# A change to a kernel

A Trainium2 kernel in raw Bass. Each change is traced through the code before it is run; then its result is given, and at the end why.

## The inputs

From the reference program:

~~~python
D_MODEL = 1024
BATCH = 1
SEQ = 1024
DEPTH = 1
DEC_BATCH = 8
DEC_SEQ = 1
PAST_LEN = 8192
PAGE_SIZE = 128
NSA_HEADS = 8
NSA_KV_HEADS = 2
NSA_HPG = NSA_HEADS // NSA_KV_HEADS
HEAD_DIM = 64
NSA_WIDTH = NSA_HEADS * HEAD_DIM
CMP_BLOCK = 32
CMP_STRIDE = 16
CMP_HID = 256
SEL_BLOCK = 64
SEL_TOPN = 16
WINDOW = 512
Q_BLOCK = 64
MLSTM_HEADS = 4
MLSTM_DK = 128
MLSTM_DV = 128
MLSTM_WIDTH = MLSTM_HEADS * MLSTM_DV
MLSTM_CHUNK = 64
FFN_HIDDEN = ((8 * D_MODEL + 3 * 256 - 1) // (3 * 256)) * 256
REL_BUCKETS = 32
REL_MAX_DIST = 1024
N_KV_GROUPS = 6
OFF_QA = 0
OFF_KVA = OFF_QA + NSA_WIDTH
OFF_GA = OFF_KVA + N_KV_GROUPS * NSA_KV_HEADS * HEAD_DIM
OFF_QB = OFF_GA + 3 * NSA_HEADS
OFF_KB = OFF_QB + MLSTM_HEADS * MLSTM_DK
OFF_VB = OFF_KB + MLSTM_HEADS * MLSTM_DK
OFF_IFB = OFF_VB + MLSTM_WIDTH
OFF_OB = OFF_IFB + 2 * MLSTM_HEADS
OFF_MG = OFF_OB + MLSTM_WIDTH
N_IN = OFF_MG + 2 * D_MODEL
NEG = -1e30
BIG = 1e9
EPS = 1e-6
~~~

The reference program's inputs, by name, type and shape:

~~~text
x_prompt: float32 [1, 1024, 1024]
x_sample: float32 [8, 1, 1024]
c_prompt: float32 [1, 1024]
c_sample: float32 [8, 1024]
cache_nsa_kv: float32 [1, 640, 128, 4, 2, 64]
cache_nsa_win: float32 [1, 8, 512, 2, 2, 64]
state_mlstm_C: float32 [1, 8, 4, 128, 128]
state_mlstm_n: float32 [1, 8, 4, 128]
state_mlstm_m: float32 [1, 8, 4]
page_table: int32 [8, 64]
rel_bias: float32 [32, 8]
w_ada: float32 [1, 1024, 6144]
b_ada: float32 [1, 6144]
norm_mix_g: float32 [1, 1024]
norm_ffn_g: float32 [1, 1024]
w_in: float32 [1, 1024, 5408]
mlstm_gate_b: float32 [1, 8]
cmp_pe: float32 [1, 2, 32, 64]
cmp_w1: float32 [1, 2, 32, 64, 256]
cmp_w2: float32 [1, 2, 256, 64]
mlstm_norm_g: float32 [1, 512]
w_branch_a: float32 [1, 512, 1024]
w_branch_b: float32 [1, 512, 1024]
w_out: float32 [1, 1024, 1024]
w_ffn_in: float32 [1, 1024, 5632]
w_ffn_out: float32 [1, 2816, 1024]
w_ada_final: float32 [1024, 2048]
b_ada_final: float32 [2048]
norm_final_g: float32 [1024]
~~~

## The kernel

This version passes the check below. Parts that the changes do not touch are left out, as marked.

~~~python
from contextlib import ExitStack
import numpy as np
import concourse.bass as bass
from concourse import mybir
F32 = mybir.dt.float32
F32R = mybir.dt.float32r
I32 = mybir.dt.int32
U32 = mybir.dt.uint32
ALU = mybir.AluOpType
ACT = mybir.ActivationFunctionType
AX = mybir.AxisListType
P = 128
D = 1024
T = 1024
B = 8
# ... lines 16 to 18 left out
GT = TT // 3
NG = 3
H = 8
G = 2
HD = 64
PAST = 8192
# ... lines 25 to 27 left out
STRIDE = 16
NPIECE = PAST // STRIDE
# ... lines 30 to 35 left out
MH = 4
MD = 128
FF = 2816
NBUCKET = 32
# ... lines 40 to 47 left out
NEG = -1e30
FLOOR = -1e20
EPS = 1e-6
BUCKET_START = [*range(16), 16, 21, 27, 35, 46, 59, 77, 99, 128, 166, 216, 280, 363, 470, 609, 790]
NREV = 8320
NFWD = 1152
# ... lines 54 to 56 left out
class Chain:
    def __init__(self, eng, sem, base=0):
        self.eng, self.sem, self.base, self.n, self.per = eng, sem, base, 0, None
    def start(self, i, per):
        self.i, self.per, self.n = i, per, 0
    def step(self, ins):
        ins.then_inc(self.sem, 1)
        self.n += 1
    def link(self, ins):
        self.step(ins)
        if self.per is None:
            self.eng.wait_ge(self.sem, self.base + self.n)
        else:
            self.eng.wait_ge(self.sem, self.i * self.per + self.base + self.n)
    def done(self):
        assert self.per == self.n, (self.per, self.n)
class Core:
    def __init__(self, nc, ins, outs):
        self.nc, self.i, self.o = nc, ins, outs
        self.ctx = ExitStack()
        self.stage_sems = []
    def sem(self, name, start=0):
        s = self.nc.alloc_semaphore(name=name)
        if start:
            self.nc.gpsimd.sem_inc(s, start)
        self.stage_sems.append(s)
        return s
# ... lines 84 to 89 left out
    def sb(self, name, shape, dt=F32, ctx=None):
        return (ctx or self.ctx).enter_context(self.nc.sbuf_tensor(name, shape, dt))
    def ps(self, name, shape):
        return self.ctx.enter_context(self.nc.psum_tensor(name, shape, F32))
    def dram(self, name, shape, dt=F32):
        return self.nc.dram_tensor(name, shape, dt).ap()
def shared_buffers(k):
    k.bank = [k.ps(f"bank{n}", [P, 512]) for n in range(8)]
    k.ident = k.sb("ident", [P, P])
    k.ones = k.sb("ones", [P, P])
    k.vecT = k.sb("vecT", [P, NVEC])
    k.modT = k.sb("modT", [P, 64, 9])
    k.modA = k.sb("modA", [P, 3, DK, 9])
    k.bias_cmp = k.sb("bias_cmp", [64, 512])
    k.bias_win = k.sb("bias_win", [64, 512])
# ... lines 105 to 107 left out
    k.biasfwd_d = k.dram("biasfwd_d", (H, NFWD))
    k.biasrev_d = k.dram("biasrev_d", (B * H, NREV))
# ... lines 110 to 116 left out
def cache_compress(k):
# ... lines 118 to 120 left out
    HP = NPIECE // 2
# ... lines 122 to 136 left out
    s_wa, s_ad, s_ads, s_adT, s_mod, s_modA = (k.sem(f"s_c_{x}") for x in ("wa", "ad", "ads", "adT", "mod", "modA"))
# ... lines 138 to 141 left out
        crow, adas = scratch[0:9, :], scratch[:, 0:512]
# ... lines 143 to 154 left out
        hs = k.sb("chs", [P, 2, G, NPIECE], ctx=ctx)
# ... lines 156 to 244 left out
            def modulation(m):
                pe.wait_ge(s_wa, 16 * (m + 1))
                for half in range(2):
                    for q in range(4):
                        mm = pe.matmul(k.bank[7][32 * q:32 * q + 32, :], cT[:, 4 * half + q, :], wada[:, 4 * half + q, :],
                                       start=(half == 0), stop=(half == 1))
                mm.then_inc(s_ad, 1)
# ... lines 252 to 541 left out
def norm(k, tag, src, n, dst, keep=None, load=None, rest=None):
    nc = k.nc
    shift = (0, 24, 48)[n]
    s_sq, s_sum, s_ms, s_rt, s_rstd = (k.sem(f"{x}_{tag}") for x in ("s_sq", "s_sum", "s_ms", "s_rt", "s_rstd"))
# ... lines 546 to 548 left out
    with ExitStack() as ctx:
        sq = k.sb(f"sq_{tag}", [P, 4, GT], ctx=ctx)
# ... lines 551 to 568 left out
        def squares(eng, g, odd, sem):
            if load is not None:
                eng.wait_ge(s_load[g], 16)
            for c in range(odd, DK, 2):
                f = g * DK + c
                x = src[:, c, GT * g:GT * g + GT]
                if f >= 4:
                    eng.wait_ge(s_sum, f - 3)
                ins = eng.tensor_tensor(sq[:, f % 4, :], x, x, ALU.mult) if odd else eng.activation(sq[:, f % 4, :], x, ACT.Square)
                ins.then_inc(sem, 1)
        @block.scalar
        def _(act):
# ... lines 581 to 583 left out
            def scale(g):
                w = GT if g < NG - 1 else T - GT * (NG - 1)
                for c in range(DK):
                    f = g * DK + c
                    act.wait_ge(s_mul, f + 1)
                    act.activation(dst[:, c, GT * g:GT * g + w], tmp[:, f % 4, 0:w], ACT.Identity, scale=k.modA[:, n, c, 0:1],
                                   bias=k.modT[:, shift + c, 0:1]).then_inc(s_out, 1)
            def scale_round(g):
                w = GT if g < NG - 1 else T - GT * (NG - 1)
                for c in range(DK + 1):
                    f = g * DK + c
                    if c < DK:
                        act.wait_ge(s_mul, f + 1)
                        act.activation(tmp[:, f % 4, 0:w], tmp[:, f % 4, 0:w], ACT.Identity, scale=k.modA[:, n, c, 0:1],
                                       bias=k.modT[:, shift + c, 0:1]).then_inc(s_out, 1)
# ... lines 599 to 603 left out
            if rest is not None:
                scale = scale_round
# ... lines 606 to 675 left out
def mlstm_project(k):
# ... lines 677 to 679 left out
    s_w, s_gb = [k.sem(f"s_mw{j}") for j in range(2)], k.sem("s_gb")
# ... lines 681 to 683 left out
    with ExitStack() as ctx:
# ... lines 685 to 719 left out
        def _(pe):
# ... lines 721 to 732 left out
            def turn(r):
# ... lines 734 to 741 left out
                else:
                    mm = pe.transpose(b[0:m, 0:32], smT[:, tokens(ti)], k.ident[0:32, 0:32])
# ... lines 744 to 757 left out
            pe.matmul(k.bank[0][:, 0:8], k.ones[0:1, :], gb[0:1, :], start=True, stop=True).then_inc(s_gbb, 1)
        @block.scalar
        def _(act):
            def round_w(u):
                act.wait_ge(s_w[u % 2], 16 * (u // 2 + 1) + (16 if u == 12 else 0))
# ... lines 763 to 765 left out
                act.activation(wH[:, u % 2, :, 0:n], w[:, u % 2, :, 0:n], ACT.Copy).then_inc(s_wh, 1)
            round_w(0)
            round_w(1)
            for u in range(NU):
                for g in range(NG):
                    t = slice(GT * g, GT * g + GT)
                    dst = (k.qbT[:, u % 4, t], k.kbT[:, u % 4, t], vT[:, u % 4, t], smT[:, t])[u // 4]
                    act.wait_ge(s_fill, NG * u + g + 1)
                    act.activation(dst, k.bank[(NG * u + g) % 4][0:width(u), 0:GT], ACT.Copy,
                                   scale=float(MD) ** -0.5 if u // 4 == 1 else 1.0).then_inc(s_ev, 1)
# ... lines 776 to 778 left out
        def _(dve):
            def rest_w(u):
                n = width(u)
                dve.wait_ge(s_wh, u + 1)
                dve.tensor_tensor(wL[:, u % 2, :, 0:n], w[:, u % 2, :, 0:n], wH[:, u % 2, :, 0:n], ALU.subtract).then_inc(s_wl, 1)
            def keep(r):
# ... lines 785 to 787 left out
                if kind == 0:
                    dst = k.kb[:, ti, :] if ti < NTI else k.kb_s[:, :]
                elif kind == 1:
                    dst = k.vb[:, ti, :, 0:MD] if ti < NTI else k.vb_s[:, :, 0:MD]
# ... lines 792 to 796 left out
            dve.memset(k.vb[:, :, :, MD:MD + 1], 1.0).then_inc(s_one, 1)
            dve.memset(k.vb_s[:, :, MD:MD + 1], 1.0).then_inc(s_one, 1)
# ... lines 799 to 801 left out
                    for r in range(3):
                        keep(r)
            rest_w(12)
            for r in range(3, 27):
                keep(r)
            dve.wait_ge(s_gbb, 1)
            dve.tensor_copy(gbb[:, :], k.bank[0][:, 0:8]).then_inc(s_gbs, 1)
            dve.wait_ge(s_gbs, 1)
            dve.wait_ge(s_trs, 27)
            dve.tensor_tensor(k.small[:, :, 24:32], k.small[:, :, 24:32], gbb[:, :].unsqueeze(1).to_broadcast([P, NTI, 8]), ALU.add).then_inc(s_add, 1)
# ... lines 812 to 822 stand in the diff
    NC = T // P
    W = MD + 1
    wada_v = k.i["w_ada"][0].rearrange("(k p) n -> p k n", p=P)
    wfin_v = k.i["w_ada_final"].rearrange("(k p) n -> p k n", p=P)
    with ExitStack() as ctx:
        adas = k.sb("madas", [P, 512], ctx=ctx)
        wada = k.sb("mwada", [P, 2, DK, 512], ctx=ctx)
        tab = k.sb("tab", [64, NBUCKET], ctx=ctx)
        rev = k.sb("rev", [64, NREV], ctx=ctx)
        fwd = k.sb("fwd", [H, NFWD], ctx=ctx)
        tri = k.sb("tri", [P, P], ctx=ctx)
        low = k.sb("low", [P, P], ctx=ctx)
        g1 = k.sb("mg1", [P, NC, MH], ctx=ctx)
        g2 = k.sb("mg2", [P, NC, MH], ctx=ctx)
        lf = k.sb("lf", [P, NC, MH], ctx=ctx)
        bc = k.sb("bcum", [P, NC, MH], ctx=ctx)
# ... lines 839 to 868 stand in the diff
            pool.affine_select(out=tri[:, :], in_=tri[:, :], compare_op=ALU.is_ge, fill=0.0, base=0,
# ... lines 870 to 889 stand in the diff
            dve.tensor_scalar(g2[:, :, :], f, 0.0, None, ALU.min).then_inc(s_lf, 1)
            dve.wait_ge(s_e, 2)
            dve.wait_ge(s_lf, 1)
            dve.tensor_tensor(lf[:, :, :], g2[:, :, :], g1[:, :, :], ALU.subtract).then_inc(s_lf, 1)
            dve.wait_ge(s_bc, 1)
# ... lines 895 to 1007 stand in the diff
            pe.wait_ge(s_tri, 4)
            pe.matmul(k.bank[0][:, 0:NC * MH], tri[:, :], lf[:, :, :].rearrange("p c h -> p (c h)"), start=True, stop=True)
            pe.matmul(k.bank[1][:, 0:NC * MH], k.ones[:, :], lf[:, :, :].rearrange("p c h -> p (c h)"), start=True, stop=True).then_inc(s_bc, 1)
            pe.wait_ge(s_lf, 4)
            def modulation(m):
                pe.wait_ge(s_wa[m % 2], 16 * (m // 2 + 1))
                if m:
                    pe.wait_ge(s_mod, m)
                for half in range(2):
                    for q in range(4):
                        mm = pe.matmul(k.bank[7][32 * q:32 * q + 32, :], k.cT[:, 4 * half + q, :], wada[:, m % 2, 4 * half + q, :],
                                       start=(half == 0), stop=(half == 1))
                mm.then_inc(s_ad, 1)
            def modulation_turn(m):
                pe.wait_ge(s_ads, m + 1)
# ... lines 1023 to 1062 stand in the diff
        @block.sync
        def _(sp):
            for m in range(NC):
                if m >= 2:
# ... lines 1067 to 1087 stand in the diff
def mlstm_decode(k):
    nc = k.nc
    W = MD + 1
    BH = B * MH
    s_in, s_chain, s_e, s_bcp, s_bcs, s_km, s_U, s_C = (k.sem(f"s_d_{x}") for x in ("in", "chain", "e", "bcp", "bcs", "km", "U", "C"))
    s_nT, s_h, s_sum, s_rt, s_st, s_nrow = (k.sem(f"s_d_{x}") for x in ("nT", "h", "sum", "rt", "st", "nrow"))
    with ExitStack() as ctx:
        C = k.sb("Cs", [P, BH, W], ctx=ctx)
        n0 = k.sb("n0", [BH, P], ctx=ctx)
        nrow = k.sb("nrow", [BH, P], ctx=ctx)
# ... lines 1098 to 1102 left out
        ein = k.sb("dein", [B, 3, MH], ctx=ctx)
# ... lines 1104 to 1108 left out
        hT = k.sb("dhT", [P, MH, B], ctx=ctx)
# ... lines 1110 to 1113 left out
        i_, f = k.small_s[:, 24:28], k.small_s[:, 28:32]
        @block.sync
        def _(sp):
            sp.dma_start(m0[:, :], k.i["state_mlstm_m"][0]).then_inc(s_in, 16)
            sp.dma_start(n0[:, :], k.i["state_mlstm_n"][0].rearrange("b h d -> (b h) d")).then_inc(s_in, 16)
            sp.dma_start(C[:, :, 0:MD], k.i["state_mlstm_C"][0].rearrange("b h d e -> d (b h) e")).then_inc(s_in, 16)
            sp.wait_ge(s_C, 2 + len(groups))
            sp.dma_start(k.o["C_sample"][0].rearrange("b h d e -> d (b h) e"), C[:, :, 0:MD]).then_inc(s_st, 16)
            sp.wait_ge(s_chain, 4)
            sp.dma_start(k.o["m_sample"][0], mm_[:, :]).then_inc(s_st, 16)
            sp.wait_ge(s_nrow, 1)
            sp.dma_start(k.o["n_sample"][0].rearrange("b h d -> (b h) d"), nrow[:, :]).then_inc(s_st, 16)
            sp.wait_ge(s_st, 48)
        @block.vector
        def _(dve):
            ch = Chain(dve, s_chain)
            ch.link(dve.scalar_tensor_tensor(out=g1[:, :], in0=f, scalar=-1.0, in1=f, op0=ALU.mult, op1=ALU.max))
            dve.wait_ge(s_e, 2)
            dve.wait_ge(s_in, 48)
            ch.link(dve.scalar_tensor_tensor(out=g2[:, :], in0=f, scalar=0.0, in1=g1[:, :], op0=ALU.min, op1=ALU.subtract))
            ch.link(dve.tensor_tensor(g2[:, :], g2[:, :], m0[:, :], ALU.add))
            ch.link(dve.tensor_tensor(mm_[:, :], g2[:, :], i_, ALU.max))
            ch.link(dve.tensor_tensor(ein[:, 0], g2[:, :], mm_[:, :], ALU.subtract))
            ch.link(dve.tensor_scalar(ein[:, 1], mm_[:, :], -1.0, None, ALU.mult))
            ch.link(dve.tensor_tensor(ein[:, 2], i_, mm_[:, :], ALU.subtract))
            dve.wait_ge(s_e, 3)
            ch.link(dve.tensor_tensor(dg[:, :, :, :], k.ident[0:B, 0:B].unsqueeze(1).unsqueeze(3).to_broadcast([B, 2, B, MH]),
                                      ein[:, 0:2].unsqueeze(2).to_broadcast([B, 2, B, MH]), ALU.mult))
            ch.link(dve.tensor_tensor(kws[:, :].rearrange("b (h d) -> b h d", h=MH), k.kb_s[:, :].rearrange("b (h d) -> b h d", h=MH),
                                      ein[:, 2].unsqueeze(2).to_broadcast([B, MH, MD]), ALU.mult))
            for b in range(B):
                dve.tensor_scalar(km[:, b, :], kws[:, :], k.ident[0:B, b:b + 1], None, ALU.mult).then_inc(s_km, 1)
# ... lines 1146 to 1148 left out
            dve.tensor_copy(C[:, :, MD:W], k.bank[6][:, 0:BH].unsqueeze(2)).then_inc(s_C, 1)
            dve.wait_ge(s_bcs, 1)
            dve.wait_ge(s_C, 1)
            dve.tensor_tensor(C[:, :, :], C[:, :, :], wb[:, 0].unsqueeze(2).to_broadcast([P, BH, W]), ALU.mult).then_inc(s_C, 1)
            dve.wait_ge(s_C, 2)
            for n, (a, w) in enumerate(groups):
                dve.wait_ge(s_U, n + 1)
                dve.tensor_tensor(C[:, a:a + w, :], C[:, a:a + w, :],
                                  k.bank[n % 6][:, 0:w * W].rearrange("p (n e) -> p n e", n=w), ALU.add).then_inc(s_C, 1)
            dve.wait_ge(s_C, 2 + len(groups))
# ... lines 1159 to 1161 left out
            den = k.bank[1][:, 0:BH].rearrange("p (h b) -> p h b", h=MH)
# ... lines 1163 to 1173 left out
            dve.wait_ge(s_rt, 1)
# ... lines 1175 to 1180 left out
        def _(act):
            act.wait_ge(s_chain, 1)
            act.activation(g1[:, :], g1[:, :], ACT.Exp, scale=-1.0).then_inc(s_e, 1)
# ... lines 1184 to 1216 left out
def nsa_project(k):
# ... lines 1218 to 1220 left out
    s_w, s_wh, s_wl = [k.sem(f"s_n_w{j}") for j in range(2)], k.sem("s_n_wh"), k.sem("s_n_wl")
    s_fill, s_ev, s_tr, s_trs, s_out = (k.sem(f"s_n_{x}") for x in ("fill", "ev", "tr", "trs", "out"))
    s_gate, s_qs, s_u = k.sem("s_n_gate"), k.sem("s_n_qs"), [k.sem(f"s_n_u{g}") for g in range(NG)]
    with ExitStack() as ctx:
# ... lines 1225 to 1294 left out
        def _(act):
# ... lines 1296 to 1303 left out
            for u in range(NU):
                for g in range(NG):
                    t = slice(GT * g, GT * g + GT)
                    act.wait_ge(s_fill, NG * u + g + 1)
                    act.activation(k.qT[:, u, t] if u < 4 else kvT[:, u - 4, t], k.bank[(NG * u + g) % 4][:, 0:GT], ACT.Copy,
                                   scale=float(HD) ** -0.5 if u < 4 else 1.0).then_inc(s_ev, 1)
# ... lines 1310 to 1327 left out
def prompt_compress(k):
# ... lines 1329 to 1334 left out
    s_q0, s_qp, s_pt, s_gt, s_st, s_sig = (k.sem(f"s_ds_{x}") for x in ("q0", "qp", "pt", "gt", "st", "sig"))
    s_const, s_sc, s_ch, s_nm, s_exp, s_p, s_imp = (k.sem(f"s_ds_{x}") for x in ("const", "sc", "ch", "nm", "exp", "p", "imp"))
# ... lines 1337 to 1346 left out
        mx = k.sb("dsmx", [64, 1], ctx=ctx)
# ... lines 1348 to 1361 left out
        S = k.sb("dsS", [64, NPIECE], ctx=ctx)
# ... lines 1363 to 1523 left out
def prompt_attention(k):
# ... lines 1525 to 1531 left out
    SW = T + 5 * P + 64
    SLOTS = 3
# ... lines 1534 to 1557 left out
        last = (ns + nw) // P
# ... lines 1559 to 1580 left out
        S = k.sb("Sp", [P, SLOTS, G, SW], ctx=ctx)
        PT = k.sb("PTp", [P, 2, 14, G, P], ctx=ctx)
        mxp = k.sb("mxp", [P, 2, G, 3, 2], ctx=ctx)
        mx = k.sb("mxr", [P, 2, G, 3], ctx=ctx)
# ... lines 1585 to 1643 left out
            def scores(u, c):
                ti, j = units[u]
                n = first_chunk[u] + c
                if u == 0:
                    pe.wait_ge(s_mz, 1)
                if n >= 2:
                    pe.wait_ge(s_add, chunk_adds[n - 1])
                for kind, lo, w, at in chunks(ti)[c]:
                    for g in range(G):
                        half = slice(HD * g, HD * g + HD)
                        src = {"sel": k.ksT, "cmp": k.kcpT}.get(kind, k.kwT)
                        a = lo + (P * max(ti - 4, 0) if kind in ("far", "win") else 0)
                        mm = pe.matmul(k.bank[2 * (n % 2) + g][:, at:at + w], k.qT[half, j, P * ti:P * ti + P], src[half, a:a + w],
                                       start=True, stop=True)
                mm.then_inc(s_sc, 1)
# ... lines 1659 to 1677 left out
            def products(u):
                ti, j = units[u]
                ns, nw, nn = keys(ti)
                pe.wait_ge(s_pta, by_act(first_fill[u + 1]))
                pe.wait_ge(s_ptd, by_dve(first_fill[u + 1]))
                if u:
                    pe.wait_ge(s_om, u)
                n = (ns + nw) // P + 1
                for t in range(n):
                    br, first, last = (1, 0, ti) if t <= ti else (2, ti + 1, n - 2) if t < n - 1 else (0, t, t)
                    for g in range(G):
                        d = slice(HD * g, HD * g + HD)
                        if t <= ti:
                            v, w = k.kv[:, t, 384 + HD * g:384 + HD * g + HD], P
                        elif t < n - 1:
                            v, w = k.kv[:, max(ti - 4, 0) + t - (ti + 1), 640 + HD * g:640 + HD * g + HD], P
                        else:
                            v, w = k.vcp[0:nn, d], nn
                        mm = pe.matmul(k.bank[7][d, P * br:P * br + P], v, PT[0:w, u % 2, t, g, :], start=(t == first), stop=(t == last))
                mm.then_inc(s_pv, 1)
# ... lines 1698 to 1762 left out
            def bounds(u):
                dve.wait_ge(s_add, adds[u + 1])
                dve.tensor_reduce(mx[:, u % 2], mxp[:, u % 2, :, :, 0:2 if units[u][0] >= 4 else 1], AX.X, ALU.max).then_inc(s_nmr, 1)
                dve.wait_ge(s_nmr, u + 1)
                if u >= 2:
                    dve.wait_ge(s_exp, u - 1)
                dve.tensor_scalar(nm[:, u % 2], mx[:, u % 2], FLOOR, -1.0, ALU.max, ALU.mult).then_inc(s_nm, 1)
# ... lines 1770 to 1776 left out
            def output(u):
                dve.wait_ge(s_pv, u + 1)
                dve.wait_ge(s_pta, by_act(first_fill[u + 1]))
                dve.wait_ge(s_ptd, by_dve(first_fill[u + 1]))
                if u >= 2:
                    dve.wait_ge(s_o, u - 1)
                dve.tensor_tensor(ob[:, u % 2], k.bank[7][:, 0:3 * P].rearrange("p (b q) -> p b q", b=3), rT[:, u % 2], ALU.mult).then_inc(s_om, 1)
# ... lines 1784 to 1831 left out
def decode_attention(k):
    nc = k.nc
    BG = B * G
    NSELK = TOPN * SEL
    NEAR = PAST // SEL - 13
    s_bias, s_far, s_pc = (k.sem(f"s_da_{x}") for x in ("bias", "far", "pc"))
    s_q0, s_qp, s_vc, s_z, s_const, s_ch = (k.sem(f"s_da_{x}") for x in ("q0", "qp", "vc", "z", "const", "ch"))
# ... lines 1839 to 1848 left out
        S = k.sb("dS", [64, 1024 + NSELK], ctx=ctx)
# ... lines 1850 to 1852 left out
        mx = k.sb("dmx", [64, 4], ctx=ctx)
# ... lines 1854 to 2052 left out
    cs = c if isinstance(c, slice) else bass.ds(c, 1)
# ... lines 2054 to 2063 left out
        mm = pe.matmul(out, a[x], b[y], start=start and n == 0, stop=stop and n == 2)
# ... lines 2065 to 2294 left out
    s_hm = k.sem("s_f_hm", start=2)
# ... lines 2296 to 2306 left out
        hm = k.sb("fhm", [P, 2, GT], ctx=ctx)
# ... lines 2308 to 2455 left out
            k.hbT = k.sb("hbT", [P, MH, TT], ctx=actx)
# ... lines 2457 to 2460 left out
                k.qbT = k.sb("qbT", [P, MH, TT], ctx=ctx)
                k.kbT = k.sb("kbT", [P, MH, TT], ctx=ctx)
                k.kb = k.sb("kb", [P, NTI, 512], ctx=ctx)
                k.kb_s = k.sb("kb_s", [B, 512], ctx=ctx)
                k.vb = k.sb("vb", [P, NTI, MH, MD + 1], ctx=ctx)
# ... lines 2466 to 2540 left out
def kernel(**inputs):
# ... lines 2542 to 2546 left out
    arrays, ins, outs = {}, {}, {}
# ... lines 2548 to 2550 left out
        ins[name] = nc.dram_tensor(f"in_{name}", a.shape, _mybir.dt.from_np(a.dtype), kind="ExternalInput").ap()
    for name, shape in _OUTS:
        outs[name] = nc.dram_tensor(f"out_{name}", shape, F32, kind="ExternalOutput").ap()
# ... lines 2554 to 2556 left out
~~~

## The check

Each version is built for the chip and then run in the instruction-level simulator with its race detector on. The run must end, and the outputs must be finite and agree with the reference within bounds. A version can fail by a data race, a semaphore race, a deadlock, NaN or inf, wrong values, a read of memory that it has not written, or a refusal by the build. The simulator fills memory that was never written with NaN and refuses most reads of bytes that still belong to an earlier tile. The race detector takes semaphore waits and drains, with what follows from them, as order. Queue order serves between TensorE's matmuls and transposes, except in the row-tile case below; on another engine it does not order a compute instruction's write after an earlier compute instruction's read, whatever the distance. It also counts as data races, when nothing orders them, two engines on one PSUM bank and 32-partition quadrant, reads included; two matmuls from different row tiles of one tiling mode into one bank and quadrant; and two Pool instructions in which different Q7 cores both read or both write the same 16 partitions, the cores being counted from each operand's start partition. A wait on an engine's compute instruction covers its earlier compute instructions. Most reads of SBUF or PSUM bytes last written under another tensor's name are refused, padding included.

## Change 1, to the kernel above

~~~diff
--- before.py
+++ after.py
@@ -812,11 +812,13 @@
             dve.tensor_tensor(k.small_s[:, 24:32], k.small_s[:, 24:32], gbb[0:B, :], ALU.add).then_inc(s_add, 1)
 def mlstm_scan(k):
     nc = k.nc
-    s_tri, s_chain, s_lf, s_bc, s_e = k.sem("s_tri"), k.sem("s_mchain"), k.sem("s_lf"), k.sem("s_bc"), k.sem("s_me")
-    s_diag, s_crow, s_cmrow, s_q, s_S, s_B, s_A, s_swT = (k.sem(f"s_m_{x}") for x in ("diag", "crow", "cm", "q", "S", "B", "A", "swT"))
-    s_E, s_w, s_swTs, s_kw, s_QC = (k.sem(f"s_m_{x}") for x in ("E", "w", "swTs", "kw", "QC"))
-    s_U, s_sw, s_C = (k.sem(f"s_m_{x}", start=1) for x in ("U", "sw", "C"))
-    s_hn, s_hT, s_hTs, s_st, s_init, s_hsq, s_hrt = (k.sem(f"s_m_{x}") for x in ("hn", "hT", "hTs", "st", "init", "hsq", "hrt"))
+    s_tri, s_ch, s_lf, s_bc, s_e, s_cs, s_init = (k.sem(f"s_m_{x}") for x in ("tri", "ch", "lf", "bc", "e", "cs", "init"))
+    s_diag, s_crow, s_cm, s_ein, s_w, s_E, s_S, s_sw, s_swT, s_swTs = (
+        k.sem(f"s_m_{x}") for x in ("diag", "crow", "cm", "ein", "w", "E", "S", "sw", "swT", "swTs"))
+    s_A, s_na, s_kw, s_B, s_num, s_Csc, s_U, s_C, s_den, s_hb = (
+        k.sem(f"s_m_{x}") for x in ("A", "na", "kw", "B", "num", "Csc", "U", "C", "den", "hb"))
+    s_mu, s_hs, s_sq, s_var, s_rt, s_hm, s_hmp, s_hT, s_hTs, s_hTa, s_st = (
+        k.sem(f"s_m_{x}") for x in ("mu", "hs", "sq", "var", "rt", "hm", "hmp", "hT", "hTs", "hTa", "st"))
     s_ad, s_ads, s_adT, s_mod, s_modA = (k.sem(f"s_m_{x}") for x in ("ad", "ads", "adT", "mod", "modA"))
     s_wa = [k.sem(f"s_m_wa{j}") for j in range(2)]
     s_tab, s_rev, s_neg, s_fwd, s_bst = (k.sem(f"s_m_{x}") for x in ("tab", "rev", "neg", "fwd", "bst"))
@@ -839,30 +841,68 @@
         bl = k.sb("blast", [P, NC, MH], ctx=ctx)
         cs = k.sb("cs", [P, NC, MH], ctx=ctx)
         diag = k.sb("mdiag", [P, MH, P], ctx=ctx)
-        cm = k.sb("cm", [P, MH, P], ctx=ctx)
-        ee = k.sb("ee", [P, MH, P], ctx=ctx)
-        sw = k.sb("sw", [P, MH, P], ctx=ctx)
+        X = k.sb("mX", [P, 2, MH, P], ctx=ctx)
+        sq = k.sb("msq", [P, MH, P], ctx=ctx)
         swT = k.sb("swT", [P, MH, P], ctx=ctx)
-        kw = k.sb("kw", [P, MH, P], ctx=ctx)
-        qc = k.sb("qc", [P, MH, P], ctx=ctx)
+        kw = k.sb("kw", [P, 2, MH, P], ctx=ctx)
         rmax = k.sb("rmax", [P, MH], ctx=ctx)
         cmax = k.sb("cmax", [P, MH], ctx=ctx)
         mx = k.sb("mx", [P, MH], ctx=ctx)
-        nmx = k.sb("nmx", [P, MH], ctx=ctx)
+        nmx = k.sb("nmx", [P, 2, MH], ctx=ctx)
         ml = k.sb("ml", [P, MH], ctx=ctx)
         mst = k.sb("mst", [P, MH], ctx=ctx)
-        ein = k.sb("ein", [P, 4, MH], ctx=ctx)
-        wx = k.sb("wx", [P, 4, MH], ctx=ctx)
+        ein = k.sb("ein", [P, 2, 4, MH], ctx=ctx)
+        wx = k.sb("wx", [P, 2, 4, MH], ctx=ctx)
         C = k.sb("Cst", [P, MH, W], ctx=ctx)
-        num = k.sb("num", [P, MH, W], ctx=ctx)
-        den = k.sb("den", [P, MH], ctx=ctx)
+        num = k.sb("num", [P, 2, MH, W], ctx=ctx)
+        den = k.sb("den", [P, 2, MH], ctx=ctx)
         hb = k.sb("hbuf", [P, NC * MH, P], ctx=ctx)
         mu = k.sb("mu", [P, NC * MH], ctx=ctx)
         var = k.sb("var", [P, NC * MH], ctx=ctx)
-        PER = 16
         block = ctx.enter_context(nc.Block())
+        def heads(c):
+            return slice(MH * c, MH * c + MH)
+        def halves(a):
+            return k.bank[a][:, 0:2 * W].rearrange("p (h e) -> p h e", h=2)
         @block.gpsimd
         def _(pool):
+            def diagonal(i):
+                if i:
+                    pool.wait_ge(s_crow, i)
+                pool.tensor_tensor(diag[:, :, :], k.ident[:, :].unsqueeze(1).to_broadcast([P, MH, P]),
+                                   cs[:, i].unsqueeze(2).to_broadcast([P, MH, P]), ALU.mult).then_inc(s_diag, 1)
+            def weighted_keys(i):
+                pool.wait_ge(s_w, i + 1)
+                if i >= 2:
+                    pool.wait_ge(s_U, i - 1)
+                pool.tensor_tensor(kw[:, i % 2], k.kb[:, i].rearrange("p (h d) -> p h d", h=MH),
+                                   wx[:, i % 2, 2].unsqueeze(2).to_broadcast([P, MH, P]), ALU.mult).then_inc(s_kw, 1)
+            def scaled_state(i):
+                pool.wait_ge(s_B, i + 1)
+                pool.tensor_tensor(C[:, :, :], C[:, :, :], wx[:, i % 2, 3].unsqueeze(2).to_broadcast([P, MH, W]), ALU.mult).then_inc(s_Csc, 1)
+            def output(i):
+                pool.wait_ge(s_den, i + 1)
+                pool.tensor_tensor(hb[:, heads(i), :], num[:, i % 2, :, 0:MD], den[:, i % 2].unsqueeze(2).to_broadcast([P, MH, MD]),
+                                   ALU.mult).then_inc(s_hb, 1)
+            def centred(i):
+                pool.wait_ge(s_mu, i + 1)
+                pool.tensor_tensor(hb[:, heads(i), :], hb[:, heads(i), :], mu[:, heads(i)].unsqueeze(2).to_broadcast([P, MH, MD]),
+                                   ALU.subtract).then_inc(s_hs, 1)
+            ends = BUCKET_START[1:] + [PAST + 1]
+            buckets = list(enumerate(zip(BUCKET_START, ends)))
+            def biases(part):
+                if part == 0:
+                    pool.memset(rev[:, PAST + 1:NREV], NEG).then_inc(s_neg, 1)
+                    pool.wait_ge(s_tab, 16 * B)
+                if part < 3:
+                    for n, (lo, hi) in (buckets[0:20], buckets[20:31], buckets[31:32])[part]:
+                        pool.tensor_copy(rev[:, PAST - hi + 1:PAST - lo + 1], tab[:, n:n + 1].to_broadcast([64, hi - lo])).then_inc(s_rev, 1)
+                if part == 3:
+                    pool.wait_ge(s_rev, NBUCKET)
+                    pool.wait_ge(s_neg, 1)
+                    pool.tensor_copy(fwd[:, :], rev[0:H, PAST + 127:PAST + 127 - NFWD:-1]).then_inc(s_fwd, 1)
+                    pool.tensor_copy(k.bias_cmp[:, :], rev[:, 31:31 + 512 * STRIDE:STRIDE]).then_inc(s_fwd, 1)
+                    pool.tensor_copy(k.bias_win[:, :], rev[:, PAST - 511:PAST + 1]).then_inc(s_fwd, 1)
             pool.memset(tri[:, :], 1.0).then_inc(s_tri, 1)
             pool.memset(low[:, :], 0.0).then_inc(s_tri, 1)
             pool.wait_ge(s_tri, 2)
@@ -870,20 +910,91 @@
                                pattern=[[1, P]], channel_multiplier=-1).then_inc(s_tri, 1)
             pool.affine_select(out=low[:, :], in_=low[:, :], compare_op=ALU.is_ge, fill=NEG, base=0,
                                pattern=[[-1, P]], channel_multiplier=1).then_inc(s_tri, 1)
-            ends = BUCKET_START[1:] + [PAST + 1]
-            pool.memset(rev[:, PAST + 1:NREV], NEG).then_inc(s_neg, 1)
-            pool.wait_ge(s_tab, 16 * B)
-            for n, (lo, hi) in enumerate(zip(BUCKET_START, ends)):
-                pool.tensor_copy(rev[:, PAST - hi + 1:PAST - lo + 1], tab[:, n:n + 1].to_broadcast([64, hi - lo])).then_inc(s_rev, 1)
-            pool.wait_ge(s_rev, NBUCKET)
-            pool.wait_ge(s_neg, 1)
-            pool.tensor_copy(fwd[:, :], rev[0:H, PAST + 127:PAST + 127 - NFWD:-1]).then_inc(s_fwd, 1)
-            pool.tensor_copy(k.bias_cmp[:, :], rev[:, 31:31 + 512 * STRIDE:STRIDE]).then_inc(s_fwd, 1)
-            pool.tensor_copy(k.bias_win[:, :], rev[:, PAST - 511:PAST + 1]).then_inc(s_fwd, 1)
+            pool.wait_ge(s_cs, 1)
+            diagonal(0)
+            diagonal(1)
+            weighted_keys(0)
+            for i in range(NC):
+                scaled_state(i)
+                if i + 2 < NC:
+                    diagonal(i + 2)
+                if i:
+                    centred(i - 1)
+                if i + 1 < NC:
+                    weighted_keys(i + 1)
+                output(i)
+                if i < 4:
+                    biases(i)
+            centred(NC - 1)
+            pool.wait_ge(s_rt, 2)
+            for c in range(1, NC, 2):
+                pool.tensor_tensor(hb[:, heads(c), :], hb[:, heads(c), :], var[:, heads(c)].unsqueeze(2).to_broadcast([P, MH, MD]),
+                                   ALU.mult).then_inc(s_hmp, 1)
         @block.vector
         def _(dve):
-            ch = Chain(dve, s_chain)
+            ch = Chain(dve, s_ch)
             f, i_ = k.small[:, :, 28:32], k.small[:, :, 24:28]
+            crow = k.bank[0][:, :].rearrange("p (h s) -> p h s", h=MH)
+            def front(i):
+                dve.wait_ge(s_crow, i + 1)
+                if i >= 2:
+                    dve.wait_ge(s_swT, i - 1)
+                ch.step(dve.tensor_reduce(cmax[:, :], crow, AX.X, ALU.max))
+                dve.tensor_tensor(X[:, i % 2], crow, low[:, :].unsqueeze(1).to_broadcast([P, MH, P]), ALU.add).then_inc(s_cm, 1)
+                dve.wait_ge(s_cm, i + 1)
+                ch.link(dve.tensor_reduce(rmax[:, :], X[:, i % 2], AX.X, ALU.max))
+            def bounds(i):
+                csi, bci = cs[:, i], bc[:, i]
+                ch.step(dve.tensor_tensor(mx[:, :], rmax[:, :], mst[:, :], ALU.max))
+                ch.link(dve.tensor_tensor(ml[:, :], cmax[:, :], mst[:, :], ALU.max))
+                if i >= 2:
+                    dve.wait_ge(s_E, i - 1)
+                    dve.wait_ge(s_w, i - 1)
+                ch.step(dve.tensor_scalar(nmx[:, i % 2], mx[:, :], -1.0, None, ALU.mult))
+                ch.step(dve.tensor_tensor(ein[:, i % 2, 0], mst[:, :], mx[:, :], ALU.subtract))
+                ch.step(dve.tensor_tensor(ein[:, i % 2, 2], csi, ml[:, :], ALU.subtract))
+                ch.link(dve.tensor_tensor(ein[:, i % 2, 3], mst[:, :], ml[:, :], ALU.subtract))
+                ch.link(dve.tensor_tensor(mst[:, :], bl[:, i], ml[:, :], ALU.add))
+                dve.tensor_tensor(ein[:, i % 2, 1], nmx[:, i % 2], bci, ALU.subtract).then_inc(s_ein, 1)
+            def scores(i):
+                dve.wait_ge(s_E, i + 1)
+                dve.wait_ge(s_S, i + 1)
+                dve.tensor_tensor(X[:, i % 2], k.bank[1][:, :].rearrange("p (h s) -> p h s", h=MH), X[:, i % 2], ALU.mult).then_inc(s_sw, 1)
+            def carried(i):
+                dve.wait_ge(s_w, i + 1)
+                dve.wait_ge(s_B, i + 1)
+                if i >= 2:
+                    dve.wait_ge(s_hb, i - 1)
+                for a in range(2):
+                    dve.tensor_tensor(num[:, i % 2, 2 * a:2 * a + 2, :], halves(5 + a),
+                                      wx[:, i % 2, 0, 2 * a:2 * a + 2].unsqueeze(2).to_broadcast([P, 2, W]), ALU.mult).then_inc(s_num, 1)
+            def state(i):
+                dve.wait_ge(s_Csc, i + 1)
+                dve.wait_ge(s_U, i + 1)
+                for a in range(2):
+                    dve.tensor_tensor(C[:, 2 * a:2 * a + 2, :], C[:, 2 * a:2 * a + 2, :], halves(5 + a), ALU.add).then_inc(s_C, 1)
+            def divided(i):
+                dve.wait_ge(s_num, 2 * i + 2)
+                dve.wait_ge(s_A, i + 1)
+                for a in range(2):
+                    n = num[:, i % 2, 2 * a:2 * a + 2, :]
+                    dve.tensor_tensor(n, n, halves(3 + a), ALU.add).then_inc(s_na, 1)
+                dve.wait_ge(s_na, 2 * i + 2)
+                z, d = num[:, i % 2, :, MD:W], den[:, i % 2]
+                ch.link(dve.scalar_tensor_tensor(out=d.unsqueeze(2), in0=z, scalar=-1.0, in1=z, op0=ALU.mult, op1=ALU.max))
+                ch.link(dve.tensor_tensor(d, d, wx[:, i % 2, 1], ALU.max))
+                dve.reciprocal(d, d).then_inc(s_den, 1)
+            def modulation(m):
+                dve.wait_ge(s_adT, m + 1)
+                dve.tensor_tensor(k.modT[:, 4 * m + 32:4 * m + 36, :], k.bank[7][:, 0:36].rearrange("p (c r) -> p c r", r=9),
+                                  k.vecT[:, 4 * m + 32:4 * m + 36].unsqueeze(2).to_broadcast([P, 4, 9]), ALU.add).then_inc(s_mod, 1)
+            def means(i):
+                dve.wait_ge(s_hb, i + 1)
+                ch.link(dve.tensor_reduce(mu[:, heads(i)], hb[:, heads(i), :], AX.X, ALU.add))
+                dve.tensor_scalar(mu[:, heads(i)], mu[:, heads(i)], 1.0 / MD, None, ALU.mult).then_inc(s_mu, 1)
+            def variances(i):
+                dve.wait_ge(s_sq, i + 1)
+                dve.tensor_reduce(var[:, heads(i)], sq[:, :, :], AX.X, ALU.add).then_inc(s_var, 1)
             dve.memset(mst[:, :], 0.0).then_inc(s_init, 1)
             dve.memset(C[:, :, :], 0.0).then_inc(s_init, 1)
             ch.link(dve.scalar_tensor_tensor(out=g1[:, :, :], in0=f, scalar=-1.0, in1=f, op0=ALU.mult, op1=ALU.max))
@@ -895,113 +1006,89 @@
             dve.tensor_copy(bc[:, :, :], k.bank[0][:, 0:NC * MH].rearrange("p (c h) -> p c h", h=MH)).then_inc(s_lf, 1)
             dve.tensor_copy(bl[:, :, :], k.bank[1][:, 0:NC * MH].rearrange("p (c h) -> p c h", h=MH)).then_inc(s_lf, 1)
             dve.wait_ge(s_lf, 4)
-            ch.link(dve.tensor_tensor(cs[:, :, :], i_, bc[:, :, :], ALU.subtract))
+            dve.tensor_tensor(cs[:, :, :], i_, bc[:, :, :], ALU.subtract).then_inc(s_cs, 1)
+            dve.wait_ge(s_cs, 1)
             dve.wait_ge(s_init, 2)
             dve.wait_ge(s_tri, 4)
-            base = ch.n
-            with dve.Fori(0, NC) as i:
-                ch.base = base
-                ch.start(i, PER)
-                csi = cs[:, bass.ds(i, 1), :].rearrange("p o h -> p (o h)")
-                bci = bc[:, bass.ds(i, 1), :].rearrange("p o h -> p (o h)")
-                dve.tensor_tensor(diag[:, :, :], k.ident[:, :].unsqueeze(1).to_broadcast([P, MH, P]),
-                                  csi.unsqueeze(2).to_broadcast([P, MH, P]), ALU.mult).then_inc(s_diag, 1)
-                crow = k.bank[0][:, :].rearrange("p (h s) -> p h s", h=MH)
-                dve.wait_ge(s_crow, i + 1)
-                dve.tensor_reduce(cmax[:, :], crow, AX.X, ALU.max).then_inc(s_cmrow, 1)
-                ch.link(dve.tensor_tensor(cm[:, :, :], crow, low[:, :].unsqueeze(1).to_broadcast([P, MH, P]), ALU.add))
-                ch.link(dve.tensor_reduce(rmax[:, :], cm[:, :, :], AX.X, ALU.max))
-                dve.wait_ge(s_cmrow, i * 2 + 1)
-                ch.link(dve.tensor_tensor(mx[:, :], rmax[:, :], mst[:, :], ALU.max))
-                ch.link(dve.tensor_tensor(ml[:, :], cmax[:, :], mst[:, :], ALU.max))
-                ch.link(dve.tensor_scalar(nmx[:, :], mx[:, :], -1.0, None, ALU.mult))
-                ch.link(dve.tensor_tensor(ein[:, 0], mst[:, :], mx[:, :], ALU.subtract))
-                ch.link(dve.tensor_tensor(ein[:, 1], nmx[:, :], bci, ALU.subtract))
-                ch.link(dve.tensor_tensor(ein[:, 2], csi, ml[:, :], ALU.subtract))
-                ch.link(dve.tensor_tensor(ein[:, 3], mst[:, :], ml[:, :], ALU.subtract))
-                dve.tensor_tensor(mst[:, :], bl[:, bass.ds(i, 1), :].rearrange("p o h -> p (o h)"), ml[:, :], ALU.add).then_inc(s_cmrow, 1)
-                dve.wait_ge(s_w, i + 1)
-                dve.tensor_tensor(kw[:, :, :], k.kb[:, bass.ds(i, 1), :].rearrange("p o (h d) -> p (o h) d", h=MH),
-                                  wx[:, 2].unsqueeze(2).to_broadcast([P, MH, P]), ALU.mult).then_inc(s_kw, 1)
-                dve.wait_ge(s_E, i * 4 + 4)
-                dve.wait_ge(s_S, i + 1)
-                dve.tensor_tensor(sw[:, :, :], k.bank[1][:, :].rearrange("p (h s) -> p h s", h=MH), ee[:, :, :], ALU.mult).then_inc(s_sw, 1)
-                dve.wait_ge(s_B, i + 1)
-                for a in range(2):
-                    last = dve.tensor_tensor(num[:, 2 * a:2 * a + 2, :], k.bank[5 + a][:, 0:2 * W].rearrange("p (h e) -> p h e", h=2),
-                                             wx[:, 0, 2 * a:2 * a + 2].unsqueeze(2).to_broadcast([P, 2, W]), ALU.mult)
-                    last.then_inc(s_QC, 1)
-                ch.link(dve.tensor_tensor(C[:, :, :], C[:, :, :], wx[:, 3].unsqueeze(2).to_broadcast([P, MH, W]), ALU.mult))
-                dve.wait_ge(s_QC, i * 2 + 2)
-                dve.wait_ge(s_A, i + 1)
-                for a in range(2):
-                    ch.link(dve.tensor_tensor(num[:, 2 * a:2 * a + 2, :], num[:, 2 * a:2 * a + 2, :],
-                                              k.bank[3 + a][:, 0:2 * W].rearrange("p (h e) -> p h e", h=2), ALU.add))
-                dve.wait_ge(s_U, i + 2)
-                for a in range(2):
-                    dve.tensor_tensor(C[:, 2 * a:2 * a + 2, :], C[:, 2 * a:2 * a + 2, :],
-                                      k.bank[5 + a][:, 0:2 * W].rearrange("p (h e) -> p h e", h=2), ALU.add).then_inc(s_C, 1)
-                ch.link(dve.scalar_tensor_tensor(out=den[:, :].unsqueeze(2), in0=num[:, :, MD:W], scalar=-1.0, in1=num[:, :, MD:W],
-                                                 op0=ALU.mult, op1=ALU.max))
-                ch.link(dve.tensor_tensor(den[:, :], den[:, :], wx[:, 1], ALU.max))
-                ch.link(dve.reciprocal(den[:, :], den[:, :]))
-                ch.link(dve.tensor_tensor(hb[:, bass.ds(i * MH, MH), :], num[:, :, 0:MD],
-                                          den[:, :].unsqueeze(2).to_broadcast([P, MH, MD]), ALU.mult))
-                ch.done()
-                dve.wait_ge(s_adT, i + 1)
-                dve.tensor_tensor(k.modT[:, bass.ds(i * 4 + 32, 4), :], k.bank[7][:, 0:36].rearrange("p (c r) -> p c r", r=9),
-                                  k.vecT[:, bass.ds(i * 4 + 32, 4)].unsqueeze(2).to_broadcast([P, 4, 9]), ALU.add).then_inc(s_mod, 1)
+            front(0)
+            bounds(0)
+            for i in range(NC):
+                scores(i)
+                carried(i)
+                if i + 1 < NC:
+                    front(i + 1)
+                state(i)
+                if i + 1 < NC:
+                    bounds(i + 1)
+                divided(i)
+                if i:
+                    modulation(i - 1)
+                    means(i - 1)
+                if i >= 2:
+                    variances(i - 2)
+            modulation(NC - 1)
+            means(NC - 1)
+            variances(NC - 2)
             dve.wait_ge(s_mod, NC)
             for n, lo, g in ((1, 32, 72), (2, 56, 80)):
                 dve.scalar_tensor_tensor(out=k.modA[:, n], in0=k.modT[:, lo:lo + 8, :], scalar=1.0,
                                          in1=k.vecT[:, g:g + 8].unsqueeze(2).to_broadcast([P, 8, 9]),
                                          op0=ALU.add, op1=ALU.mult).then_inc(s_modA, 1)
-            ch.per, ch.base = None, base + NC * PER
-            ch.n = 0
-            n = NC * MH
-            ch.link(dve.tensor_reduce(mu[:, :], hb[:, :, :], AX.X, ALU.add))
-            ch.link(dve.tensor_scalar(mu[:, :], mu[:, :], 1.0 / MD, None, ALU.mult))
-            for c in range(NC):
-                s = slice(MH * c, MH * c + MH)
-                dve.tensor_tensor(hb[:, s, :], hb[:, s, :], mu[:, s].unsqueeze(2).to_broadcast([P, MH, MD]), ALU.subtract).then_inc(s_hn, 1)
-            for c in range(NC):
-                dve.wait_ge(s_hsq, c + 1)
-                dve.tensor_reduce(var[:, MH * c:MH * c + MH], (ee if c % 2 else cm)[:, :, :], AX.X, ALU.add).then_inc(s_hn, 1)
-            dve.wait_ge(s_hn, 2 * NC)
-            ch.link(dve.tensor_scalar(var[:, :], var[:, :], 1.0 / MD, EPS, ALU.mult, ALU.add))
-            dve.wait_ge(s_hrt, 1)
-            ch.link(dve.reciprocal(var[:, :], var[:, :]))
-            for c in range(NC):
-                s = slice(MH * c, MH * c + MH)
-                dve.tensor_tensor(hb[:, s, :], hb[:, s, :], var[:, s].unsqueeze(2).to_broadcast([P, MH, MD]), ALU.mult).then_inc(s_hn, 1)
-            for c in range(NC):
+            variances(NC - 1)
+            dve.wait_ge(s_var, NC)
+            dve.tensor_scalar(var[:, :], var[:, :], 1.0 / MD, EPS, ALU.mult, ALU.add).then_inc(s_var, 1)
+            dve.wait_ge(s_rt, 1)
+            dve.reciprocal(var[:, :], var[:, :]).then_inc(s_rt, 1)
+            dve.wait_ge(s_rt, 2)
+            dve.wait_ge(s_hs, NC)
+            for c in range(0, NC, 2):
+                dve.tensor_tensor(hb[:, heads(c), :], hb[:, heads(c), :], var[:, heads(c)].unsqueeze(2).to_broadcast([P, MH, MD]),
+                                  ALU.mult).then_inc(s_hm, 1)
+            for c in range(0, NC, 2):
                 dve.wait_ge(s_hT, c + 1)
                 dve.tensor_tensor(k.hbT[:, :, P * c:P * c + P], k.bank[c % 4][:, :].rearrange("p (h t) -> p h t", h=MH),
                                   k.vecT[:, 88:92].unsqueeze(2).to_broadcast([P, MH, P]), ALU.mult).then_inc(s_hTs, 1)
         @block.scalar
         def _(act):
-            act.wait_ge(s_chain, 1)
+            def weights(i):
+                act.wait_ge(s_ein, i + 1)
+                if i >= 2:
+                    act.wait_ge(s_kw, i - 1)
+                    act.wait_ge(s_Csc, i - 1)
+                    act.wait_ge(s_den, i - 1)
+                act.activation(wx[:, i % 2], ein[:, i % 2], ACT.Exp).then_inc(s_w, 1)
+                for h in range(MH):
+                    ins = act.activation(X[:, i % 2, h, :], X[:, i % 2, h, :], ACT.Exp, bias=nmx[:, i % 2, h:h + 1])
+                ins.then_inc(s_E, 1)
+            def squares(i):
+                act.wait_ge(s_hs, i + 1)
+                if i:
+                    act.wait_ge(s_var, i)
+                act.activation(sq[:, :, :], hb[:, heads(i), :], ACT.Square).then_inc(s_sq, 1)
+            act.wait_ge(s_ch, 1)
             act.activation(g1[:, :, :], g1[:, :, :], ACT.Exp, scale=-1.0).then_inc(s_e, 1)
             act.wait_ge(s_e, 1)
             act.activation(g1[:, :, :], g1[:, :, :], ACT.Ln, bias=1.0).then_inc(s_e, 1)
-            with act.Fori(0, NC) as i:
-                act.wait_ge(s_U, i + 1)
-                act.activation(qc[:, :, :], k.qbT[:, :, bass.ds(i * P, P)], ACT.Copy).then_inc(s_q, 1)
-                act.wait_ge(s_cmrow, i * 2 + 2)
-                act.activation(wx[:, :, :], ein[:, :, :], ACT.Exp).then_inc(s_w, 1)
-                for h in range(MH):
-                    act.activation(ee[:, h, :], cm[:, h, :], ACT.Exp, bias=nmx[:, h:h + 1]).then_inc(s_E, 1)
+            weights(0)
+            for i in range(NC):
+                act.wait_ge(s_swT, i + 1)
+                if i:
+                    act.wait_ge(s_A, i)
+                act.activation(swT[:, :, :], k.bank[2][:, :].rearrange("p (h s) -> p h s", h=MH), ACT.Copy).then_inc(s_swTs, 1)
                 act.wait_ge(s_ad, i + 1)
                 act.activation(adas[:, :], k.bank[7][:, :], ACT.Copy).then_inc(s_ads, 1)
-                act.wait_ge(s_swT, i + 1)
-                act.activation(swT[:, :, :], k.bank[2][:, :].rearrange("p (h s) -> p h s", h=MH), ACT.Copy).then_inc(s_swTs, 1)
-            for c in range(NC):
-                act.wait_ge(s_hn, c + 1)
-                if c >= 2:
-                    act.wait_ge(s_hn, NC + c - 1)
-                act.activation((ee if c % 2 else cm)[:, :, :], hb[:, MH * c:MH * c + MH, :], ACT.Square).then_inc(s_hsq, 1)
-            act.wait_ge(s_chain, 2 + NC * PER + 3)
-            act.activation(var[:, :], var[:, :], ACT.Sqrt).then_inc(s_hrt, 1)
+                if i + 1 < NC:
+                    weights(i + 1)
+                if i:
+                    squares(i - 1)
+            squares(NC - 1)
+            act.wait_ge(s_var, NC + 1)
+            act.activation(var[:, :], var[:, :], ACT.Sqrt).then_inc(s_rt, 1)
+            for c in range(1, NC, 2):
+                act.wait_ge(s_hT, c + 1)
+                for h in range(MH):
+                    ins = act.activation(k.hbT[:, h, P * c:P * c + P], k.bank[c % 4][:, P * h:P * h + P], ACT.Copy, scale=k.vecT[:, 88 + h:89 + h])
+                ins.then_inc(s_hTa, 1)
         @block.tensor
         def _(pe):
             pe.wait_ge(s_lf, 2)
@@ -1023,40 +1110,59 @@
                 for q in range(4):
                     mm = pe.matmul(k.bank[7][:, 9 * q:9 * q + 9], adas[:, P * q:P * q + P], k.sel[:, :], start=True, stop=True)
                 mm.then_inc(s_adT, 1)
+            def row(i):
+                pe.wait_ge(s_diag, i + 1)
+                if i:
+                    pe.wait_ge(s_cm, i)
+                pe.matmul(k.bank[0][:, :], k.ones[:, :], diag[:, :, :].rearrange("p h s -> p (h s)"), start=True, stop=True).then_inc(s_crow, 1)
+            def products(i):
+                if i:
+                    pe.wait_ge(s_sw, i)
+                for h in range(MH):
+                    mm = pe.matmul(k.bank[1][:, P * h:P * h + P], k.qbT[:, h, P * i:P * i + P], k.kbT[:, h, P * i:P * i + P], start=True, stop=True)
+                mm.then_inc(s_S, 1)
+            row(0)
+            products(0)
+            row(1)
+            pe.wait_ge(s_init, 2)
             for i in range(NC):
-                pe.wait_ge(s_diag, i + 1)
-                pe.matmul(k.bank[0][:, :], k.ones[:, :], diag[:, :, :].rearrange("p h s -> p (h s)"), start=True, stop=True).then_inc(s_crow, 1)
-                pe.wait_ge(s_q, i + 1)
+                if i:
+                    pe.wait_ge(s_C, 2 * i)
+                for h in range(MH):
+                    mm = pe.matmul(k.bank[5 + h // 2][:, W * (h % 2):W * (h % 2) + W], k.qbT[:, h, P * i:P * i + P], C[:, h, :], start=True, stop=True)
+                mm.then_inc(s_B, 1)
                 pe.wait_ge(s_sw, i + 1)
+                if i:
+                    pe.wait_ge(s_swTs, i)
                 for h in range(MH):
-                    mm = pe.matmul(k.bank[1][:, P * h:P * h + P], qc[:, h, :], k.kbT[:, h:h + 1, bass.ds(i * P, P)].rearrange("p o t -> p (o t)"),
-                                   start=True, stop=True)
-                mm.then_inc(s_S, 1)
+                    mm = pe.transpose(k.bank[2][:, P * h:P * h + P], X[:, i % 2, h, :], k.ident[:, :])
+                mm.then_inc(s_swT, 1)
+                pe.wait_ge(s_kw, i + 1)
+                pe.wait_ge(s_num, 2 * i + 2)
+                for h in range(MH):
+                    mm = pe.matmul(k.bank[5 + h // 2][:, W * (h % 2):W * (h % 2) + W], kw[:, i % 2, h, :], k.vb[:, i, h, :], start=True, stop=True)
+                mm.then_inc(s_U, 1)
                 modulation(i)
-                pe.wait_ge(s_C, i * 2 + 1)
+                pe.wait_ge(s_swTs, i + 1)
+                if i:
+                    pe.wait_ge(s_na, 2 * i)
                 for h in range(MH):
-                    mm = pe.matmul(k.bank[5 + h // 2][:, W * (h % 2):W * (h % 2) + W], qc[:, h, :], C[:, h, :], start=True, stop=True)
-                mm.then_inc(s_B, 1)
-                pe.wait_ge(s_sw, i + 2)
-                for h in range(MH):
-                    mm = pe.transpose(k.bank[2][:, P * h:P * h + P], sw[:, h, :], k.ident[:, :])
-                mm.then_inc(s_swT, 1)
+                    mm = pe.matmul(k.bank[3 + h // 2][:, W * (h % 2):W * (h % 2) + W], swT[:, h, :], k.vb[:, i, h, :], start=True, stop=True)
+                mm.then_inc(s_A, 1)
+                if i + 1 < NC:
+                    products(i + 1)
+                if i + 2 < NC:
+                    row(i + 2)
                 modulation_turn(i)
-                pe.wait_ge(s_swTs, i + 1)
-                v = k.vb[:, bass.ds(i, 1), :, :]
-                for h in range(MH):
-                    mm = pe.matmul(k.bank[3 + h // 2][:, W * (h % 2):W * (h % 2) + W], swT[:, h, :], v[:, :, h, :].rearrange("p o e -> p (o e)"),
-                                   start=True, stop=True)
-                mm.then_inc(s_A, 1)
-                pe.wait_ge(s_QC, i * 2 + 2)
-                for h in range(MH):
-                    mm = pe.matmul(k.bank[5 + h // 2][:, W * (h % 2):W * (h % 2) + W], kw[:, h, :], v[:, :, h, :].rearrange("p o e -> p (o e)"),
-                                   start=True, stop=True)
-                mm.then_inc(s_U, 1)
             for c in range(NC):
-                pe.wait_ge(s_hn, 2 * NC + c + 1)
-                if c >= 4:
-                    pe.wait_ge(s_hTs, c - 3)
+                if c % 2 == 0:
+                    pe.wait_ge(s_hm, c // 2 + 1)
+                    if c >= 4:
+                        pe.wait_ge(s_hTs, (c - 4) // 2 + 1)
+                else:
+                    pe.wait_ge(s_hmp, c // 2 + 1)
+                    if c >= 4:
+                        pe.wait_ge(s_hTa, (c - 4) // 2 + 1)
                 for h in range(MH):
                     mm = pe.transpose(k.bank[c % 4][:, P * h:P * h + P], hb[:, MH * c + h, :], k.ident[:, :])
                 mm.then_inc(s_hT, 1)
@@ -1067,21 +1173,20 @@
                     sp.wait_ge(s_ad, m - 1)
                 src = wada_v[:, :, 512 * (8 + m):512 * (9 + m)] if m < 4 else wfin_v[:, :, 512 * (m - 4):512 * (m - 3)]
                 sp.dma_start(wada[:, m % 2], src).then_inc(s_wa[m % 2], 16)
-                if m == 1:
+                if m == 0:
                     with nc.allow_non_contiguous_dma(reason="a 32 x 8 table, transposed"):
                         for b in range(B):
                             sp.dma_start(tab[8 * b:8 * b + 8, :], k.i["rel_bias"].rearrange("n h -> h n")).then_inc(s_tab, 16)
-                if m == 3:
-                    sp.wait_ge(s_rev, NBUCKET)
-                    sp.wait_ge(s_neg, 1)
-                    sp.dma_start(k.biasrev_d, rev[:, :]).then_inc(s_bst, 16)
-                    sp.wait_ge(s_fwd, 3)
-                    sp.dma_start(k.biasfwd_d, fwd[:, :]).then_inc(s_bst, 16)
-            sp.wait_ge(s_C, 2 * NC + 1)
+            sp.wait_ge(s_rev, NBUCKET)
+            sp.wait_ge(s_neg, 1)
+            sp.dma_start(k.biasrev_d, rev[:, :]).then_inc(s_bst, 16)
+            sp.wait_ge(s_fwd, 3)
+            sp.dma_start(k.biasfwd_d, fwd[:, :]).then_inc(s_bst, 16)
+            sp.wait_ge(s_C, 2 * NC)
             sp.dma_start(k.o["C_prompt"][0, 0].rearrange("h d e -> d h e"), C[:, :, 0:MD]).then_inc(s_st, 16)
             with nc.allow_non_contiguous_dma(reason="512 normalizer entries"):
                 sp.dma_start(k.o["n_prompt"][0, 0].rearrange("h d -> d h"), C[:, :, MD:W].rearrange("p h o -> p (h o)")).then_inc(s_st, 16)
-            sp.wait_ge(s_cmrow, 2 * NC)
+            sp.wait_ge(s_ein, NC)
             sp.dma_start(k.o["m_prompt"][0], mst[0:1, :]).then_inc(s_st, 16)
             sp.wait_ge(s_st, 48)
             sp.wait_ge(s_bst, 32)
~~~

### Trace

1. The hunks in diff order.
 - Semaphores: `mlstm_scan` gets new names (`s_ch`, `s_cs`, `s_cm`, `s_ein`, `s_num`, `s_Csc`, `s_den`, `s_hb` and others). None has `start=1` any more. `s_ad`, `s_ads`, `s_adT`, `s_mod` and `s_wa` stay.
 - Buffers: `cm`, `ee` and `sw` become `X` (two slots) and `sq`; `kw`, `nmx`, `ein`, `wx`, `num` and `den` get two slots; `qc` goes.
 - Pool: takes over the diagonal, weighted keys, state scaling, `output` and `centred`; the bias copies are split into four parts in the loop.
 - Vector: the `Fori` body becomes functions called from an unrolled, skewed loop. `modulation(i - 1)` runs in trip i.
 - Scalar: `weights`, a copy of bank 2, a copy of bank 7 to `adas`, `squares`, and odd output chunks.
 - Tensor: `row`, `products`, then a new order in the loop: B, transposes, U, `modulation(i)`, A, `products(i+1)`, `row(i+2)`, `modulation_turn(i)`.
 - Sync: the table load moves to m == 0, the bias stores move after the weight loads, and end counts change.

2. Space and operands. `X` is 2·4·128·4 = 4096 bytes per partition, as `cm` and `ee` together were; `sq` has the 2048 of `sw`; the second `kw` slot takes the 2048 of `qc`. The second `num` slot adds 4·129·4 = 2064 bytes and the small tiles a few dozen. Growth is near 2 KiB, so no sum is needed. Pool operands (`diag`, `cs`, `kw`, `wx`, `C`, `num`, `den`, `hb`, `mu`, `var`) are all SBUF. The Trainium skill states that GpSimd has no PSUM access, and none is asked for here.

3. Bank 0 and `diag`. `diagonal(0)` follows `s_cs` ≥ 1, which follows `s_lf` ≥ 4, so the copies of `bc` and `bl` out of banks 0 and 1 are finished. `row(0)` waits `s_diag` ≥ 1. `diagonal(1)` waits `s_crow` ≥ 1 before rewriting the single `diag`. `row(1)` waits `s_diag` ≥ 2 and `s_cm` ≥ 1. Does `s_cm` cover the `cmax` reduction, which also reads bank 0? That reduction is an earlier Vector instruction, and a wait on an engine's compute instruction covers its earlier compute instructions. In the middle, `row(4)` waits `s_cm` ≥ 4, set by `front(3)`. Ordered.

4. `X`. `front(2)` writes slot 0 after `s_swT` ≥ 1, so the transpose of trip 0 has read it. `weights(0)` waits `s_ein` ≥ 1, issued after the mask add and `rmax`. `scores(0)` waits `s_E` ≥ 1 and `s_S` ≥ 1. The transpose waits `s_sw` ≥ 1. The chain is whole.

5. Small tiles on Vector. Is `mst` rewritten while the `ein` steps still read it? `ein[...,3]` is a `link`, whose wait counts the preceding steps too, so those reads are done. `nmx` slot i%2 in `bounds(2)` waits `s_E` ≥ 1 and `s_w` ≥ 1; `weights(0)` itself waited on `s_ein`, so Vector's own read of `nmx` is covered as well.

6. Banks 5 and 6 and `C`, trip 0. PE waits `s_init` ≥ 2, then B raises `s_B` to 1. `carried(0)` waits `s_w` and `s_B`, reads both banks and raises `s_num` to 2. PE waits `s_kw` ≥ 1 and `s_num` ≥ 2 and writes U into the same banks. `scaled_state(0)` waits `s_B` ≥ 1; Pool already waited `s_w` ≥ 1 in `weighted_keys(0)`, so `wx` is ready. `state(0)` waits `s_Csc` ≥ 1 and `s_U` ≥ 1 and raises `s_C` to 2. B of trip 1 waits `s_C` ≥ 2. No gap appears.

7. PE order in trip 0 after U. `modulation(0)` waits `s_wa[0]` ≥ 16; the line `if m:` skips the `s_mod` wait. It raises `s_ad` to 1. Then PE waits `s_swTs` ≥ 1, and A raises `s_A` to 1. `products(1)` waits `s_sw` ≥ 1, and `row(2)` waits `s_diag` ≥ 3 and `s_cm` ≥ 2. `front(1)` on Vector needs only `s_crow` ≥ 2 from `row(1)`, so `s_cm` gets to 2. `diagonal(2)` follows `scaled_state(0)` and waits `s_crow` ≥ 2, already met. `modulation_turn(0)` waits `s_ads` ≥ 1, which Scalar gives after `s_ad` ≥ 1, and raises `s_adT` to 1. Trip 0 ends on PE.

8. Vector in trip 0: `scores(0)`, `carried(0)`, `front(1)`, `state(0)`, `bounds(1)`, `divided(0)`. The last waits `s_num` ≥ 2 and `s_A` ≥ 1, both reached. Because `if i:` is false at i = 0, `modulation(0)` is not called, so `s_mod` is still 0 when Vector enters trip 1.

9. Trip 1. PE: B, transposes and U are reached, since Vector runs `scores(1)` and `carried(1)` (which needs `s_hb` only from i = 2), and Pool runs `weighted_keys(1)` in its trip 0. Next comes `modulation(1)`, whose lines are `pe.wait_ge(s_wa[m % 2], 16 * (m // 2 + 1))` and `if m: pe.wait_ge(s_mod, m)`. With m = 1 this asks `s_mod` ≥ 1. Who raises `s_mod`? The only printed increment is in Vector's `modulation`, `.then_inc(s_mod, 1)`; the semaphore is made without a start value.

10. Can Vector reach that call? In trip 1 it runs `front(2)` (`s_crow` ≥ 3 from `row(2)`, done), `state(1)` (`s_U` ≥ 2, before PE's wait), `bounds(2)`, then `divided(1)`, and only after that `modulation(0)`. `divided(1)` has `dve.wait_ge(s_A, i + 1)`, that is `s_A` ≥ 2. `s_A` is raised by `mm.then_inc(s_A, 1)` after the A matmuls, and those of trip 1 stand after `modulation(1)` on PE.

11. The cycle: PE is held at `s_mod` ≥ 1; Vector is held at `s_A` ≥ 2; A of trip 1 lies behind PE's wait, and `modulation(0)` lies behind Vector's. Does anything let PE pass? The Trainium skill says TensorE may pull weight loads ahead of matmuls in flight, but matmuls start and complete in program order, so A cannot pass `modulation(1)`. Could Scalar or Sync raise either semaphore? No line of theirs increments `s_mod` or `s_A`. In the removed code Vector's modulation of trip i stood at the end of its own trip, after a `divided` part whose A lay behind `modulation(i)` only, so `s_mod` reached i before PE's next trip.

12. The remaining places lie mostly past the stop. `s_rt` runs 0, 1 by the square root, 2 by the reciprocal, ordered by waits. `s_var` reaches NC, then NC + 1. The final transposes wait `s_hTs` or `s_hTa` for the bank of c − 4: c = 4 asks `s_hTs` ≥ 1 and c = 5 asks `s_hTa` ≥ 1, matching the bank owners. Sync's bias stores wait `s_rev`, `s_neg` and `s_fwd`, whose counts match Pool's.

13. Weighing. No unordered access showed in trip 0 or in trip 1 before the stop, and nothing printed makes the build refuse an operand. The circular wait of `modulation(1)` on `s_mod` and `divided(1)` on `s_A` holds on every schedule, since both queues are fixed and each semaphore has one producer. The forecast is a hang in the second chunk of the scan.

Verdict before the run: it deadlocks (chance of passing: 3 in 100).

### Result

The version deadlocked.

~~~text
DeadlockException: Deadlock detected!
simulate(): machine quiescent with 47 timeline(s) still parked — deadlock:
  core 0 I-18126: parked on SemWait { wait: SyncWait { sync_type: semaphore, id: 128, ant_name: Some("s_m_mu"), wait_mode: sem_ge_imm, wait_value: Some(1), wait_reg: None }, receive_overhead_ns: 35 }
  core 0 I-18321: parked on SemWait { wait: SyncWait { sync_type: semaphore, id: 118, ant_name: Some("s_m_A"), wait_mode: sem_ge_imm, wait_value: Some(2), wait_reg: None }, receive_overhead_ns: 7 }
  core 0 I-18672: parked on SemWait { wait: SyncWait { sync_type: semaphore, id: 139, ant_name: Some("s_m_ad"), wait_mode: sem_ge_imm, wait_value: Some(2), wait_reg: None }, receive_overhead_ns: 8 }
[cut]
~~~

## Trying a fix

Step 11 found this cycle. Vector's park on `s_m_A` ≥ 2 is `divided(1)`; Scalar's on `s_m_ad` ≥ 2 and Pool's on `s_m_mu` ≥ 1 follow from it. The cut message omits PE's `s_mod` ≥ 1. `modulation(i - 1)` must precede `divided(i)`.

~~~diff
--- before.py
+++ after.py
@@ -1021,7 +1021,8 @@
                 if i + 1 < NC:
                     bounds(i + 1)
+                if i:
+                    modulation(i - 1)
                 divided(i)
                 if i:
-                    modulation(i - 1)
                     means(i - 1)
                 if i >= 2:
~~~

In trip 1, `modulation(0)` needs only `s_adT` ≥ 1, which `modulation_turn(0)` raises at the end of PE's trip 0. It then raises `s_mod` to 1 before Vector waits for A, so PE passes and A follows. No count, buffer or bank 7 order changes. The remaining risk is a race in later trips or the tail that the stop hid; the waits recounted there close. Chance of passing: 88 in 100.

The patched version passed the check.

The run confirms that modulation ahead of the division ends the cycle and that no second fault shows (not run on a chip). The patch cures it by reordering, adds no wait and keeps the skew, but that modulation no longer follows the division. "Must precede" is too strong: `modulation(i)` behind A on Tensor looks able to serve too, untried.

## Why change 1 failed

The deciding rule is in the code: each of two in-order queues waits for an increment that stands behind the other's wait. The Trainium skill adds that matmuls start and complete in program order, so a chip would hang too (not run). Before the change, Vector's modulation of a trip needed nothing from Tensor's next trip, so the wait there could always be met.

The trace in hindsight. The forecast was right, and steps 8 to 11 decided it. Step 2 says the small tiles grow by "a few dozen" bytes: the second slots of `nmx`, `ein`, `wx` and `den` add 16 + 64 + 64 + 16 = 160 bytes. Step 11 says of the removed code that "`s_mod` reached i before PE's next trip", which holds but is one short of showing that wait met: the next trip's wait needs increment i + 1, from Vector's modulation of trip i, and Tensor could enter that trip earlier, held there by `s_diag`. Neither touches the verdict. No second fault was named, and the patched version passed. No deciding step rests on left-out lines.

To carry over. When a loop is skewed so that one engine performs trip i - 1's work in trip i, check that the work which releases another queue's wait does not stand behind a wait that can be met only after that other queue's wait is released.
